# A change to a kernel

A Trainium2 kernel in raw Bass. Each change is traced through the code before it is run; then its result is given, and at the end why.

## The inputs

From the reference program:

~~~python
D_MODEL = 1024
BATCH = 1
SEQ = 256
DEPTH = 2
N_MIXERS = 2
N_POOL_GROUPS = 4
POOL_GROUP = D_MODEL // N_POOL_GROUPS
POOL_WINDOWS = (2, 4, 8, 16)
N_HEADS = 16
QK_NOPE = 64
QK_ROPE = 32
V_HEAD = 64
Q_LORA = D_MODEL // 4
KV_LORA = D_MODEL // 8
ROPE_THETA = 10000.0
D_FF = 11 * D_MODEL // 4
Q_BLOCK = 128
EPS = 1e-6
N_MOD = 9
N_POOL_LAYERS = (DEPTH + 1) // 2
N_MLA_LAYERS = DEPTH // 2
ATTN_SCALE = (QK_NOPE + QK_ROPE) ** -0.5
DEPTH_2 = 1
CONV_DIM = 512
CONV_WIDTH = 3
NSA_HEADS = 8
NSA_KV_GROUPS = 2
NSA_HPG = NSA_HEADS // NSA_KV_GROUPS
NSA_HEAD_DIM = 64
NSA_DIM = NSA_HEADS * NSA_HEAD_DIM
CMP_LEN = 32
CMP_STRIDE = 16
CMP_HIDDEN = 256
SLC_LEN = 64
SLC_TOPN = 8
SLC_FORCE_BONUS = 1e6
WINDOW = 512
NSA_QBLOCK = 64
GDN_HEADS = 4
GDN_HEAD_DIM = 128
GDN_DIM = GDN_HEADS * GDN_HEAD_DIM
GDN_CONV = 4
GDN_CHUNK = 64
N_BRANCH = 3
BRANCH_DIM = 512
D_IN = 3 * CONV_DIM + NSA_DIM + 6 * NSA_KV_GROUPS * NSA_HEAD_DIM + 3 * NSA_HEADS + 4 * GDN_DIM + 2 * GDN_HEADS
def setup_inputs(seed=0):
    out = dict(first_inputs(seed))
    for name, value in second_inputs(seed + 1).items():
        if name != "x":
            out[name + "_2"] = value
    return out
def setup_inputs(seed=0):
    import zlib
    import numpy as np
    out = dict(_drawn_inputs(seed))
    spreads = {}
    factors = {'pool_b': 3.349,
     'mla_q_norm': 4.126,
     'norm_mix_2': 5.455,
     'nsa_qk_gain_2': 57.127,
     'cmp_pe_2': 64.0,
     'gdn_a_log_2': 3.159,
     'gdn_out_gain_2': 64.0,
     'b_gate_2': 24.499,
     'norm_ffn_2': 19.041,
     'b_router_group_2': 26.766,
     'b_router_expert_2': 57.524,
     'cmp_w1_2': 3.42,
     'cmp_w2_2': 3.11}
    for name, (base, spread) in spreads.items():
        noise = np.random.default_rng([zlib.crc32(name.encode()), seed]).standard_normal(out[name].shape)
        drawn = base * np.exp(spread * noise) if base else spread * noise
        out[name] = __import__('jax').numpy.asarray(drawn.astype(out[name].dtype))
    for name, factor in factors.items():
        out[name] = (out[name] * factor).astype(out[name].dtype)
    return out
~~~

## The kernel

This version passes the check below. Parts that the changes do not touch are left out, as marked.

~~~python
from contextlib import ExitStack
import concourse.bass as bass
from concourse import mybir
F32 = mybir.dt.float32
F32R = mybir.dt.float32r
ALU = mybir.AluOpType
ACT = mybir.ActivationFunctionType
AX = mybir.AxisListType
P = 128
S = 256
D = 1024
KT = D // P
TT = S // P
SLOT = KT * P
CHUNK = 3 * SLOT
RING = 6
EPS = 1e-6
DEPTH = 2
NF = 2816 // P
# ... lines 20 to 22 left out
NCMP = 15
# ... lines 24 to 33 left out
BASE = {}
# ... lines 35 to 38 left out
    BASE[_n] = _at
# ... lines 40 to 52 left out
def build(nc, stream, cols_d, ident_d, x_d, masks_d, out_d):
    ctx = ExitStack()
    with ctx:
        def sb(name, shape):
            return ctx.enter_context(nc.sbuf_tensor(name, shape, F32))
        names = {}
        def sem(name):
            if name not in names:
                names[name] = ctx.enter_context(nc.semaphore(name))
            return names[name]
        ring = sb("ring", [P, RING, CHUNK])
        X = sb("X", [P, KT, S])
        h_at = nc.sbuf_base
        H = sb("H", [P, KT, S])
# ... lines 67 to 73 left out
        modC = sb("modC", [P, DEPTH, 3, KT])
        silc = sb("silc", [P, KT])
        rstd = sb("rstd", [P, S])
        act = sb("act", [P, 2, S])
        sg = sb("sg", [P, 2, S])
        eps = sb("eps", [P, 1])
        st = sb("st", [P, 512])
        psA = ctx.enter_context(nc.psum_tensor("psA", [P, 4, 512], F32))
        psG = ctx.enter_context(nc.psum_tensor("psG", [P, 2, 512], F32))
        psS = ctx.enter_context(nc.psum_tensor("psS", [P, 2, 512], F32))
        ident, ones, before = cst[:, 0:P], cst[:, P:2 * P], cst[:, 2 * P:3 * P]
# ... lines 85 to 93 left out
        def chunk(n, a=0, b=CHUNK):
            return ring[:, n % RING, a:b]
        Y, SQ = tiles(0, 2), tiles(2, 2)
# ... lines 97 to 104 left out
        WG = [part(4 + 4 * b, 4).rearrange("p (h n) -> p h n", h=2) for b in range(2)]
        WD = [part(12 + 2 * b, 2).rearrange("p (h n) -> p h n", h=2) for b in range(3)]
        HP = part(18, 4).rearrange("p (h k s) -> p h k s", h=2, k=KT)
# ... lines 108 to 110 left out
        chunk_used, h_ready, x_ready = sem("chunk_used"), sem("h_ready"), sem("x_ready")
        full = [sem(f"chunk_full{j}") for j in range(RING)]
        def arrived(eng, n, i=0):
            if isinstance(i, int):
                eng.wait_ge(full[(n + i) % RING], 16 * ((n + i) // RING + 1))
            else:
                eng.wait_ge(full[n % RING], i * 16 // RING + 16 * (n // RING + 1))
        def take_over(eng, stage):
            arrived(eng, BASE[stage] - 1 + RING)
        class Chain:
            def __init__(self, eng, name):
                self.eng, self.name, self.n = eng, name, {}
            def link(self, ins, name=None):
                name = name or self.name
# ... lines 125 to 130 stand in the diff
                return (lambda k: modA[:, i, s, k:k + 1]), (lambda k: mod[:, i, 24 * s + k:24 * s + k + 1])
            name = "norm_mix" if n == 6 else "norm_ffn"
            return (lambda k: col(name, k)), None
        block = ctx.enter_context(nc.Block())
        @block.sync
        def _(sp):
            sp.dma_start(cols[:, :], cols_d).then_inc(sem("cols_in"), 16)
            sp.dma_start(cst[:, :], ident_d).then_inc(sem("cst_in"), 16)
            for j in range(RING):
                sp.dma_start(ring[:, j, :], stream[j, :, :]).then_inc(full[j], 16)
                if j == 2:
                    sp.dma_start(X[:, :, :], x_d).then_inc(sem("x_in"), 16)
            whole = NCHUNK // RING * RING
            with sp.Fori(1, NCHUNK // RING) as r:
                i = r * RING
                for j in range(RING):
                    sp.wait_ge(chunk_used, i + (j + 1 - RING))
                    sp.dma_start(ring[:, j, :], stream[bass.ds(i + j, 1), :, :].rearrange("o p n -> (o p) n")).then_inc(full[j], 16)
            for n in range(whole, NCHUNK):
                sp.wait_ge(chunk_used, n + 1 - RING)
                sp.dma_start(ring[:, n % RING, :], stream[n, :, :]).then_inc(full[n % RING], 16)
            sp.wait_ge(x_ready, 4 * 9)
            sp.dma_start(out_d, X[:, :, :]).then_inc(sem("out_written"), 16)
# ... lines 154 to 174 left out
        GT = st[:, 0:64].rearrange("p (t c) -> p t c", t=TT)
        GATE = st[:, 64:64 + 48].rearrange("p (t c) -> p t c", t=TT)
        NMAX = st[:, 120:124].rearrange("p (b t) -> p b t", b=2)
        SUM = st[:, 124:128].rearrange("p (b t) -> p b t", b=2)
        FAC = st[:, 128:132].rearrange("p (b t) -> p b t", b=2)
        BETA, GG, GC, EGC, KD, BG, GX = (st[:, 136 + 8 * i:144 + 8 * i] for i in range(7))
# ... lines 181 to 186 stand in the diff
        def unit_col(t, h, n):
            return t[:, n * GH + h:n * GH + h + 1]
        def per_unit(t, n):
            return t[:, n * GH:(n + 1) * GH][:, :, None].to_broadcast([P, GH, P])
# ... lines 191 to 267 left out
        def _(pe):
            def mm(out, lhsT, rhs, start, stop):
                return nc.tensor.matmul(out, lhsT, rhs, start=start, stop=stop, skip_group_check=True)
# ... lines 271 to 279 left out
            def first_ada(j):
# ... lines 281 to 288 left out
                last.then_inc(chunk_used, 1)
            def turn_ada(wide):
                pe.wait_ge(sem("ada_row"), 1 if wide else 2)
                m0, n, per, at = (0, 12, 4, 0) if wide else (12, 6, 2, 512)
                for m in range(n):
                    i, o = m // per, at + (m % per) * P
# ... lines 295 to 312 stand in the diff
                    pe.wait_ge(sem("lo_gu"), i + (t + 1))
                    if t >= 2:
                        pe.wait_ge(sem("act_ready"), i + (t - 1))
                    for u in range(2):
                        out = psG[:, t % 2, u * S:(u + 1) * S]
# ... lines 318 to 325 stand in the diff
                                              stop=(g == h == 0 and k == KT - 1))
                    last.then_inc(sem("gu_ready"), 1)
                def down(i, f, first=False, final=False):
                    t = t0 + f
                    pe.wait_ge(sem("lo_dn"), i + (t + 1))
                    pe.wait_ge(sem("act_ready"), i + (t + 1))
                    for m in range(KT):
                        for g, h in ((1, 0), (0, 1), (0, 0)):
                            last = mm(psA[:, m // 2, (m % 2) * S:(m % 2 + 1) * S],
# ... lines 335 to 341 stand in the diff
                if na:
                    with pe.Fori(0, na // RING) as g:
                        i = g * RING
# ... lines 345 to 359 left out
            def pool():
# ... lines 361 to 371 left out
                last.then_inc(chunk_used, 1)
            def mla():
# ... lines 374 to 471 left out
                for u in range(HEADS):
                    j = (u + 3) // 2
                    if u % 2 == 1 and j < HEADS // 2:
                        pe.wait_ge(sem("mla_kvout"), 8)
                        pe.wait_ge(sem("mla_q"), j)
                        if j in (2, 6):
                            pe.sem_inc(chunk_used, 1)
# ... lines 479 to 486 left out
                pe.sem_inc(chunk_used, 1)
                for m in range(KT):
# ... lines 489 to 494 left out
                    if s == 2 or m == KT - 1:
                        last.then_inc(chunk_used, 1)
            def hybrid():
                c = BASE["hyb"]
                take_over(pe, "hyb")
                def g_step(name, ins):
                    ins.then_inc(sem("gdn_pe"), 1)
# ... lines 502 to 507 left out
                def fill(s):
# ... lines 509 to 544 left out
                    if chunk_ends(s):
                        pe.sem_inc(chunk_used, 1)
# ... lines 547 to 553 left out
                def spread(out, rows, n, t):
                    return mm(out, ident[0:n, t:t + 1].to_broadcast([n, P]), rows, start=True, stop=True)
                arrived(pe, c)
# ... lines 557 to 563 stand in the diff
                fill(1)
                fill(2)
                pe.wait_ge(sem("msk_in"), 16)
# ... lines 567 to 822 left out
                for m in range(KT):
# ... lines 824 to 829 left out
                    if s == 2:
                        last.then_inc(chunk_used, 1)
                last.then_inc(sem("hyb_acc"), 1)
            def router():
                c = BASE["out"] + 2
                for t in range(TT):
# ... lines 836 to 842 stand in the diff
                    for k in range(KT):
                        last = nc.tensor.transpose(psA[:, 2 * t + k // 4, (k % 4) * P:(k % 4 + 1) * P],
                                                   H[:, k, t * P:(t + 1) * P], ident)
# ... lines 846 to 849 left out
                mm(psS[:, 0, E:2 * E], ones, ASG[:, 0, :], start=False, stop=True).then_inc(sem("rt_cnt"), 1)
                pe.wait_ge(sem("rt_max1"), 1)
                nc.tensor.transpose(psS[0:1, 0, 256:256 + P], blk(22)[:, 128:129], ident).then_inc(sem("rt_max1t"), 1)
# ... lines 853 to 855 left out
            def sparse():
# ... lines 857 to 870 left out
                def gate_up(r, p):
                    pe.wait_ge(sem("sp_xe"), r * 6 + 2 * (p + 1))
                    c = c0 + 8 * p
                    for u in range(2):
                        for k in range(KT):
                            for e in range(2):
                                g = (u * KT + k) * 2 + e
                                if g % 6 == 0:
                                    arrived(pe, c + g // 6, r * 24)
                                last = mm(psS[64 * e:64 * e + 64, u, :], XE[:, k, e * CAP:(e + 1) * CAP],
                                          half(c, g), start=(k == 0), stop=(k == KT - 1))
                                if g % 6 == 5:
                                    last.then_inc(chunk_used, 1)
                    last.then_inc(sem("sp_gu"), 1)
# ... lines 885 to 889 left out
                def down(r, p):
                    pe.wait_ge(sem("sp_htout"), r * 3 + (p + 1))
                    c = c0 + 8 * p
                    for h in range(2):
                        if p < NP - 1 or not isinstance(r, int):
                            pe.wait_ge(sem("sp_xe"), r * 6 + (2 * (p + 1) + h + 1))
                        for f in range(FE):
                            for e in range(2):
# ... lines 898 to 902 left out
                                if g % 6 == 5:
                                    last.then_inc(chunk_used, 1)
# ... lines 905 to 941 left out
                scatter(0, NP - 1, final=True).then_inc(sem("moe_acc"), 1)
            def dense():
                c0, t0 = BASE["moe"], 4 * NF
# ... lines 945 to 958 left out
                def step(r, p):
# ... lines 960 to 962 left out
                    for j in range(8):
                        e, f = divmod(j, FE)
                        pe.wait_ge(sem("act_ready"), r * 24 + (n + j - 1))
# ... lines 966 to 970 left out
                        last.then_inc(sem("gu_ready"), 1)
                    pe.wait_ge(sem("act_ready"), r * 24 + (n + 8))
                    pe.sem_inc(chunk_used, 5)
                    for h in range(2):
                        for f in range(FE):
                            for e in range(2):
# ... lines 977 to 979 left out
                                for m in range(4 * h, 4 * h + 4):
                                    first = isinstance(r, int) and p == 0 and e == f == 0 and m % 2 == 0
# ... lines 982 to 984 left out
                                if g % 6 == 5:
                                    last.then_inc(chunk_used, 1)
# ... lines 987 to 990 left out
                pe.wait_ge(chunk_used, NCHUNK)
                pe.sem_inc(sem("moe_acc"), 1)
            pe.sem_inc(sem("down_done"), 1)
            pe.wait_ge(sem("silc_ready"), 1)
# ... lines 995 to 1004 stand in the diff
            pre_norm(1)
            pool()
            post_norm(1)
            pre_norm(2)
            ffn(NF, NF, 1, ADA[2], 4)
            post_norm(2)
# ... lines 1011 to 1031 left out
        def _(ac):
            A = nc.scalar.activation
            ch = Chain(ac, "act_step")
            def root(dst, ps, scale):
                A(dst, ps, ACT.Sqrt, bias=eps[:, 0:1], scale=scale).then_inc(sem("root_ready"), 1)
            def weight_parts(i, j, c, t, f):
                arrived(ac, c, j)
                if f >= 2:
# ... lines 1040 to 1073 stand in the diff
                    ac.wait_ge(sem("act_ready"), i + (t - 1))
                A(sg[:, t % 2, :], psG[:, t % 2, 0:S], ACT.Silu).then_inc(sem("silu_ready"), 1)
            def ffn(c0, t0, nf, na=0):
                def one(i, f):
                    silu(i, t0 + f)
                    ac.wait_ge(sem("hidden"), i + (t0 + f + 1))
                    A(AP[:, f % 2, 0, :], act[:, f % 2, :], ACT.Copy).then_inc(sem("hidden_hi"), 1)
# ... lines 1081 to 1095 left out
            def mla():
                ac.wait_ge(sem("mla_lat"), 1)
                A(LSQ[:, 0, :], psA[:, 0, 0:S], ACT.Square).then_inc(sem("mla_sq"), 1)
                ac.wait_ge(sem("mla_lat"), 2)
                A(KR, psA[:, 1, 0:S], ACT.Copy).then_inc(sem("mla_sq"), 1)
# ... lines 1101 to 1107 left out
                A(LSQ[:, 2, :], psA[:, 3, 0:S], ACT.Square).then_inc(sem("mla_sq"), 1)
# ... lines 1109 to 1111 left out
                for b in range(4):
                    ac.wait_ge(sem("mla_kv"), b + 1)
                    A(KH[0:64, 4 * b:4 * b + 4:2, :], psA[0:64, b, :].rearrange("p (a s) -> p a s", a=2),
                      ACT.Copy).then_inc(sem("mla_kvout"), 1)
# ... lines 1116 to 1120 left out
                def soft(h):
# ... lines 1122 to 1124 left out
                    for t in range(TT):
                        A(PB[:, h % 4, t * S:(t + 1) * S], psA[:, h % 4, t * S:(t + 1) * S], ACT.Exp,
                          bias=NMAX[:, h % 2, t:t + 1],
# ... lines 1128 to 1134 left out
                for u in range(HEADS):
# ... lines 1136 to 1140 left out
                    A(PTB[:, u % 4, :], psG[:, u % 2, :], ACT.Copy).then_inc(sem("mla_pt"), 1)
                    if (u % 2 == 0 and u) or u == HEADS - 1:
                        p = (u + 1) // 2 - 1 if u == HEADS - 1 else u // 2 - 1
                        ac.wait_ge(sem("mla_pv"), p + 1)
                        A(MO[:, p, :], psS[:, 1, 0:S], ACT.Copy).then_inc(sem("mla_o"), 1)
            def hybrid():
                def g_step(name, ins):
                    ins.then_inc(sem("gdn_act"), 1)
# ... lines 1149 to 1152 left out
                def high(s):
                    c, a = slot_at(s)
                    arrived(ac, c)
                    A(WS[s % 3][:, 0, :], chunk(c, a, a + SLOT), ACT.Copy).then_inc(sem("slot_hi"), 1)
# ... lines 1157 to 1162 left out
                def tick(s):
# ... lines 1164 to 1169 left out
                    if s in (5, 11):
                        dst, src = UK[:, s // 3 - 1:s // 3 + 1, :], pair(s)
                        A(dst[0:64], src[0:64], ACT.Copy)
                        A(dst[64:P, :, 0:S - 1], src[64:P, :, 1:S], ACT.Copy).then_inc(sem("u_act"), 1)
                    elif s in (17, 19):
                        A(UZ[:, s - 17:s - 15, :], pair(s), ACT.Silu).then_inc(sem("u_act"), 1)
                    elif s in (33, 35):
                        A(UQ[:, s - 33:s - 31, :], pair(s), ACT.Copy).then_inc(sem("u_act"), 1)
                    elif s in (37, 39):
                        A(UKV[:, s - 37:s - 35, :], pair(s), ACT.Copy).then_inc(sem("u_act"), 1)
# ... lines 1180 to 1182 left out
                    elif s in (24, 26, 30, 32):
                        t = (24, 26, 30, 32).index(s)
                        ac.wait_ge(sem("ya_ready"), t + 1)
                        A(BM[0][0][:, t, :], CY, ACT.Copy).then_inc(sem("branch_hi"), 1)
# ... lines 1187 to 1190 left out
                for s in range(3):
                    high(s)
                for k in range(KT):
# ... lines 1194 to 1200 stand in the diff
                after("gdn_dve", GD, "z")
                A(AL, col("a_log", 0, 4), ACT.Exp)
                ch.link(A(EGC, GX, ACT.Abs))
                ch.link(A(EGC, EGC, ACT.Exp, scale=-1.0))
                g_step("ln", A(EGC, EGC, ACT.Ln, bias=ones[:, 0:1]))
# ... lines 1206 to 1237 left out
                for lev in range(1, 7):
                    for y in range(2):
                        ac.wait_ge(sem("gdn_p1"), 2 * lev - 1 + y)
                        A(blk(16)[:, 512 * y:512 * y + 512], psA[:, y, :], ACT.Copy).then_inc(sem("gdn_p1out"), 1)
# ... lines 1242 to 1284 left out
                A(BM[2][0], YG, ACT.Copy).then_inc(sem("branch_hi"), 1)
# ... lines 1286 to 1299 left out
                def copy(p):
# ... lines 1301 to 1304 left out
                    rows, w = (NCMP, S) if y == 0 else (P, 384)
                    A(NPTB[p % 2][0:rows, 0:768].rearrange("p (g s) -> p g s", g=2)[:, :, 0:w],
                      psS[0:rows, 0:2, 0:w], ACT.Copy).then_inc(sem("nsa_pt"), 1)
                def outcome(t):
                    ac.wait_ge(sem("nsa_pv"), 3 * t + 3)
                    A(BM[1][0][:, t, :], psG[:, 1, 0:S], ACT.Copy).then_inc(sem("branch_hi"), 1)
# ... lines 1311 to 1326 left out
            def router():
                ac.wait_ge(sem("rt_htok"), 1)
                A(HTOK.rearrange("p t (b n) -> p (t b) n", b=2), psA[:, :, :], ACT.Copy).then_inc(sem("htok_out"), 1)
# ... lines 1330 to 1332 left out
            def sparse():
                for b in range(NP // 2):
                    ac.wait_ge(sem("sp_gtps"), b + 1)
                    A(SELGT[:, b * 512:(b + 1) * 512], psG[:, b % 2, :], ACT.Copy).then_inc(sem("sp_gt"), 1)
                with ac.Fori(0, NP) as p:
# ... lines 1338 to 1340 left out
                    A(HT.rearrange("p f s -> p (f s)"), psS[:, 0, :], ACT.Copy).then_inc(sem("sp_htout"), 1)
            def dense():
                for j in range(NP):
                    ac.wait_ge(sem("dn_ps"), j + 1)
                    A(GB[:, j * 512:(j + 1) * 512], psG[:, j % 2, :], ACT.Copy).then_inc(sem("dn_bc"), 1)
                with ac.Fori(0, E * FE, 2) as i:
                    silu(i, 4 * NF)
                    silu(i, 4 * NF + 1)
            ac.wait_ge(sem("cols_in"), 16)
# ... lines 1350 to 1371 stand in the diff
            router()
            ac.wait_ge(sem("rt_flag"), 1)
            n = ac.value_load(most[0:1, 0:1], min_val=0, max_val=S)
# ... lines 1375 to 1380 left out
        def _(ve):
# ... lines 1382 to 1384 left out
            def ada(g0, c, j, g=0):
# ... lines 1386 to 1400 left out
                ve.sem_inc(chunk_used, 1)
            def weight_parts(i, c, t, f):
                ve.wait_ge(sem("hi_gu"), i + (t + 1))
                V.tensor_tensor(WG[f % 2][:, 1, :], chunk(c, 0, 2 * SLOT), WG[f % 2][:, 0, :],
                                ALU.subtract).then_inc(sem("lo_gu"), 1)
                ve.wait_ge(sem("hi_dn"), i + (t + 1))
                V.tensor_tensor(WD[f % 3][:, 1, :], chunk(c, 2 * SLOT, CHUNK), WD[f % 3][:, 0, :],
                                ALU.subtract).then_inc(sem("lo_dn"), 1)
                ve.wait_ge(sem("lo_gu"), i + (t + 1))
                ve.wait_ge(sem("lo_dn"), i + (t + 1))
                ve.sem_inc(chunk_used, 1)
            def mod_out(layer, a, n):
                link(V.tensor_tensor(mod[:, layer, a:a + n], psS[:, 1, 0:n],
                                     col("ada_b", 72 * layer + a, n), ALU.add))
                for s in range(3):
                    for q, out in ((1, modA), (2, modC)):
                        end = 24 * s + 8 * q + 8
                        if a < end <= a + n:
                            link(V.scalar_tensor_tensor(out[:, layer, s, :], mod[:, layer, end - 8:end], 1.0,
                                                        col("norm_g", 48 * layer + 16 * s + 8 * (q - 1), 8),
                                                        ALU.add, ALU.mult))
                            if q == 2 and s != 1:
                                link(V.tensor_scalar(out[:, layer, s, :], out[:, layer, s, :], 0.5, None, ALU.mult))
            roots = Chain(ve, "root_used")
            def root(dst):
# ... lines 1426 to 1467 stand in the diff
                    if b < 3:
                        scaled(b + 1)
                    ve.wait_ge(sem("y_scaled"), 4 * n + b + 1)
                    V.tensor_tensor(X[:, 2 * b:2 * b + 2, :], X[:, 2 * b:2 * b + 2, :], Y[:, 2 * b:2 * b + 2, :],
                                    ALU.add).then_inc(x_ready, 1)
                ve.wait_ge(x_ready, 4 * n + 8)
            def ffn(c0, t0, nf, na=0, g0=0):
                def hidden(i, f):
                    ve.wait_ge(sem("silu_ready"), i + (t0 + f + 1))
                    V.tensor_tensor(act[:, f % 2, :], sg[:, f % 2, :], psG[:, f % 2, S:2 * S],
                                    ALU.mult).then_inc(sem("hidden"), 1)
                def low(i, f):
                    ve.wait_ge(sem("hidden_hi"), i + (t0 + f + 1))
                    V.tensor_tensor(AP[:, f % 2, 1, :], act[:, f % 2, :], AP[:, f % 2, 0, :],
                                    ALU.subtract).then_inc(sem("act_ready"), 1)
# ... lines 1483 to 1502 left out
            def sparse():
# ... lines 1504 to 1522 left out
                def ys(p):
                    ve.wait_ge(sem("sp_dn"), p + 1)
                    V.tensor_copy(YS[:, 0:512], psG[:, 0, :]).then_inc(sem("sp_ys"), 1)
                    ve.wait_ge(chunk_used, p * 8 + (BASE["moe"] + 8))
                    V.tensor_copy(YS[:, 512:1024], psG[:, 1, :]).then_inc(sem("sp_ys"), 1)
# ... lines 1528 to 1534 left out
            def dense():
# ... lines 1536 to 1538 left out
                with ve.Fori(0, NP) as p:
                    for j in range(8):
# ... lines 1541 to 1546 left out
                        V.tensor_tensor(HD[:, j, :], sg[:, t % 2, :], psG[:, t % 2, S:2 * S],
                                        ALU.mult).then_inc(sem("act_ready"), 1)
# ... lines 1549 to 1576 left out
                        last.then_inc(sem("y_ready"), 1)
# ... lines 1578 to 1580 left out
            def mla():
# ... lines 1582 to 1606 left out
                def largest(h):
                    ve.wait_ge(sem("mla_score"), h + 1)
                    negate_max(psA[:, h % 4, :].rearrange("p (t s) -> p t s", t=2), h, "mla_max")
                def scaled(h):
                    ve.wait_ge(sem("mla_exp"), 2 * h + 2)
                    link(V.reciprocal(FAC[:, h % 2, :], SUM[:, h % 2, :]))
                    for t in range(TT):
                        last = V.tensor_scalar(PB[:, h % 4, t * S:(t + 1) * S], PB[:, h % 4, t * S:(t + 1) * S],
                                               FAC[:, h % 2, t:t + 1], None, ALU.mult)
                    last.then_inc(sem("mla_p"), 1)
# ... lines 1617 to 1626 left out
            def hybrid():
                def g_step(name, ins, wait=True):
                    ins.then_inc(sem("gdn_dve"), 1)
                    if wait:
                        ve.wait_ge(sem("gdn_dve"), GD[name])
# ... lines 1632 to 1845 left out
                V.tensor_tensor(BM[2][1], YG, BM[2][0], ALU.subtract).then_inc(sem("branch_lo"), 1)
# ... lines 1847 to 1855 left out
                def largest(p):
                    t, y = PAIRS[p]
                    ve.wait_ge(sem("nsa_score"), p + 1)
                    if p >= 2:
                        ve.wait_ge(sem("nsa_tr"), p - 1)
                    buf, top = NPB[p % 2], TP[p % 2]
                    for g in range(2):
                        slope = 2.0 ** (-(g * 4 + t + 1))
                        x, w = buf[:, 384 * g:384 * g + 384], (2 * NCMP if y == 0 else 384)
                        nd = MK[:, M_OK + 2:M_OK + 2 + w] if y == 0 else MK[:, M_ND:M_ND + w]
                        link(V.scalar_tensor_tensor(x[:, 0:w], nd, slope, psA[:, 2 * (p % 2) + g, 0:w],
                                                    ALU.mult, ALU.add))
                        if y == 0:
                            last = V.tensor_reduce(top[:, 2 * g:2 * g + 2],
                                                   x[:, 0:w].rearrange("p (t s) -> p t s", t=2), AX.X, ALU.max)
                        else:
                            V.tensor_reduce(top[:, 2 * g + 1:2 * g + 2], x[:, 0:S], AX.X, ALU.max)
                            last = V.tensor_reduce(top[:, 2 * g:2 * g + 1], x[:, S:384], AX.X, ALU.max)
                    link(last)
                    link(V.tensor_scalar(NM[p % 2], top, -1.0, None, ALU.mult), "nsa_max")
                def scaled(p):
                    t, y = PAIRS[p]
                    ve.wait_ge(sem("nsa_exp"), p + 1)
                    f = FC[p % 2]
                    link(V.reciprocal(f, SM[p % 2]))
                    gate = GATE[:, :, y * 8 + t:y * 8 + t + 5:4].rearrange("p i g -> p g i")
                    f3 = f.rearrange("p (g i) -> p g i", g=2)
                    link(V.tensor_tensor(f3, f3, gate, ALU.mult))
                    for g in range(2):
                        for i in range(TT):
                            a, w = (i * NCMP, NCMP) if y == 0 else ((0, S) if i else (S, P))
                            x = NPB[p % 2][:, 384 * g + a:384 * g + a + w]
                            last = V.tensor_scalar(x, x, f[:, 2 * g + i:2 * g + i + 1], None, ALU.mult)
                    link(last, "nsa_p")
                def outcome_low(t):
                    ve.wait_ge(sem("branch_hi"), 6 + t)
                    V.tensor_tensor(BM[1][1][:, t, :], psG[:, 1, 0:S], BM[1][0][:, t, :], ALU.subtract)\
# ... lines 1893 to 1903 stand in the diff
                outcome_low(3)
                for s in range(71, NFILL):
                    tick(s)
# ... lines 1907 to 1912 left out
            def router():
# ... lines 1914 to 1926 left out
                Z = w[:, 640:656].rearrange("p (i t o) -> p i t o", i=8, t=2)
                for i in range(32):
                    V.memset(W32[:, i:i + 1], float(32 - i))
# ... lines 1930 to 1936 stand in the diff
                    link(V.tensor_reduce(Z[:, best], src, AX.X, ALU.max))
                    link(V.tensor_tensor(out, src, Z[:, best].to_broadcast([P, 2, n]), ALU.is_equal))
                    link(V.tensor_tensor(out, out, weights[:, None, :].to_broadcast([P, 2, n]), ALU.mult))
                    link(V.tensor_reduce(Z[:, 7], out, AX.X, ALU.max))
                    link(V.tensor_tensor(out, out, Z[:, 7].to_broadcast([P, 2, n]), ALU.is_equal))
# ... lines 1942 to 1973 left out
            V.memset(eps[:, :], EPS)
            ve.wait_ge(sem("cols_in"), 16)
            link(V.memset(st[:, :], 0.0))
            V.memset(ONE8[:, 7:8], 1.0)
            V.memset(HALVES[0:64, 10:11], 1.0)
# ... lines 1979 to 1985 stand in the diff
            ffn(BASE["ffn0"], 0, NF, ADA[1], 1)
            ve.wait_ge(sem("ada_sum"), 8)
            mod_out(0, 18, 54)
            post_norm(0, (sem("down_done"), NF + 1), 0, 0)
# ... lines 1990 to 1996 stand in the diff
            mod_out(1, 0, 54)
            post_norm(2, (sem("down_done"), 2 * NF + 1), 0, 2)
            pre_norm(3, 2)
            ffn(BASE["ffn2"], 2 * NF, NF, ADA[3], 7)
            ve.wait_ge(sem("ada_sum"), 16)
            mod_out(1, 54, 18)
            post_norm(3, (sem("down_done"), 3 * NF + 1), 1, 0)
# ... lines 2004 to 2008 left out
            post_norm(5, (sem("down_done"), 4 * NF + 1), 1, 2)
# ... lines 2010 to 2021 left out
        def _(po):
            po.wait_ge(sem("gdn_act"), GA["gt"])
# ... lines 2024 to 2071 left out
        both = up.transpose(3, 1, 2, 0, 4).reshape(NF, P, 2 * SLOT)
# ... lines 2073 to 2094 left out
    both = np.concatenate([np.concatenate([plain] + rope), np.concatenate(rope + [plain])], axis=1) * MLA_SCALE
# ... lines 2096 to 2214 left out
~~~

## The check

Each version is built for the chip and then run in the instruction-level simulator with its race detector on. The run must end, and the outputs must be finite and agree with the reference within bounds. A version can fail by a data race, a semaphore race, a deadlock, NaN or inf, wrong values, a read of memory that it has not written, or a refusal by the build. The simulator fills memory that was never written with NaN and refuses most reads of bytes that still belong to an earlier tile. The race detector takes semaphore waits and drains, with what follows from them, as order. Queue order serves between TensorE's matmuls and transposes, except in the row-tile case below; on another engine it does not order a compute instruction's write after an earlier compute instruction's read, whatever the distance. It also counts as data races, when nothing orders them, two engines on one PSUM bank and 32-partition quadrant, reads included; two matmuls from different row tiles of one tiling mode into one bank and quadrant; and two Pool instructions in which different Q7 cores both read or both write the same 16 partitions, the cores being counted from each operand's start partition. A wait on an engine's compute instruction covers its earlier compute instructions. Most reads of SBUF or PSUM bytes last written under another tensor's name are refused, padding included.

## Change 1, to the kernel above

~~~diff
--- before.py
+++ after.py
@@ -125,6 +125,10 @@
                 self.n[name] = self.n.get(name, 0) + 1
                 ins.then_inc(sem(name), 1)
                 self.eng.wait_ge(sem(name), self.n[name])
+        def norm_at(n, post):
+            return 2 * n + 1 if post else min(2 * n, n + 6)
+        def norm_rows(post):
+            return psS[:, 0 if post else 1, S:2 * S]
         def pre_cols(n):
             if n < 6:
                 i, s = divmod(n, 3)
@@ -181,6 +185,7 @@
         AL = st[:, 200:204]
         TOP = st[:, 216:220].rearrange("p (b t) -> p b t", b=2)
         RL = st[:, 208:216]
+        RC = st[:, 400:464]
         ONE8, HALVES = st[:, 224:239], st[:, 240:262]
         NM, SM, FC, TP = ([st[:, a + 4 * b:a + 4 * b + 4] for b in range(2)] for a in (264, 272, 280, 288))
         RKC, KCSQ = st[:, 300:300 + 2 * NCMP], st[:, 332:332 + 2 * NCMP]
@@ -295,18 +300,35 @@
                     last = mm(psS[:, 1, m0 + m:m0 + m + 1], ADR[0:96, o:o + P], ident[0:96, 32 * i:32 * i + 1],
                               start=True, stop=True)
                 last.then_inc(sem("ada_sum"), 1)
-            def pre_norm(n):
+            def squares(k, post, first, final):
+                for g in range(4):
+                    last = mm(psS[32 * g:32 * g + 32, 0 if post else 1, 0:64], ones[:, 0:32],
+                              SQ[:, k, 64 * g:64 * g + 64], start=first, stop=final)
+                return last
+            def spread(n, post):
+                pe.wait_ge(sem("norm_inv"), norm_at(n, post) + 1)
+                for g in range(4):
+                    last = mm(norm_rows(post)[:, 64 * g:64 * g + 64], ident[:, 32 * g:32 * g + 1].to_broadcast([P, P]),
+                              RC, start=(g == 0), stop=True)
+                last.then_inc(sem("norm_row"), 1)
+            def pre_sums(n):
                 for k in range(KT):
                     if k % 2 == 0:
                         pe.wait_ge(sem("pre_sq"), 4 * n + k // 2 + 1)
-                    last = mm(psS[:, 0, 0:S], ones, SQ[:, k, :], start=(k == 0), stop=(k == KT - 1))
+                    last = squares(k, False, k == 0, k == KT - 1)
                 last.then_inc(sem("pre_sum"), 1)
+            def pre_norm(n):
+                pre_sums(n)
+                spread(n, False)
             def post_norm(n):
-                for k in range(KT):
-                    if k % 2 == 0:
-                        pe.wait_ge(sem("post_sq"), 4 * n + k // 2 + 1)
-                    last = mm(psS[:, 0, 0:S], ones, SQ[:, k, :], start=(k == 0), stop=(k == KT - 1))
+                for i, k in enumerate((0, 1, 2, 3, 4, 5, 6, 7) if n == 1 else (0, 1, 2, 3, 6, 7, 4, 5)):
+                    if n != 1 and k == 6:
+                        pe.wait_ge(sem("post_sq_ve"), n - (n > 1) + 1)
+                    elif k % 2 == 0:
+                        pe.wait_ge(sem("post_sq"), 3 * n + (n > 1) + k // 2 + 1)
+                    last = squares(k, True, i == 0, i == KT - 1)
                 last.then_inc(sem("post_sum"), 1)
+                spread(n, True)
             def ffn(t0, nf, layer, na=0, g0=0):
                 def gate_up(i, f):
                     t = t0 + f
@@ -318,8 +340,6 @@
                         w = WG[f % 2][:, :, u * SLOT:(u + 1) * SLOT]
                         for terms in (((1, 0), (0, 1)), ((0, 0),)):
                             for k in range(KT):
-                                if isinstance(i, int) and f == 0 and u == 0:
-                                    pe.wait_ge(sem("h_lo"), 8 * layer + k + 1)
                                 for g, h in terms:
                                     last = mm(out, w[:, g, k * P:(k + 1) * P], HP[:, h, k, :],
                                               start=(u == 0 and k == 0 and g == 1),
@@ -335,7 +355,31 @@
                                       WD[f % 3][:, g, m * P:(m + 1) * P], AP[:, t % 2, h, :],
                                       start=(first and m % 2 == 0 and g == 1), stop=final and g == h == 0)
                     last.then_inc(sem("down_done"), 1)
-                gate_up(0, 0)
+                def first_gate_up():
+                    w = WG[0]
+                    def term(u, g, h, k):
+                        return mm(psG[:, t0 % 2, u * S:(u + 1) * S], w[:, g, u * SLOT + k * P:u * SLOT + (k + 1) * P],
+                                  HP[:, h, k, :], start=(u == 0 and k == 0 and g == h == 0),
+                                  stop=(k == KT - 1 and (g, h) == ((0, 1) if u == 0 else (1, 0))))
+                    pe.wait_ge(sem("hi_gu"), t0 + 1)
+                    if t0 >= 2:
+                        pe.wait_ge(sem("act_ready"), t0 - 1)
+                    for k in range(KT):
+                        pe.wait_ge(sem("h_hi"), 8 * layer + k + 1)
+                        for u in range(2):
+                            term(u, 0, 0, k)
+                    pe.wait_ge(sem("lo_first"), layer + 1)
+                    for k in range(KT):
+                        term(0, 1, 0, k)
+                    for k in range(KT):
+                        pe.wait_ge(sem("h_lo"), 8 * layer + k + 1)
+                        for u in range(2):
+                            term(u, 0, 1, k)
+                    pe.wait_ge(sem("lo_gu"), t0 + 1)
+                    for k in range(KT):
+                        last = term(1, 1, 0, k)
+                    last.then_inc(sem("gu_ready"), 1)
+                first_gate_up()
                 gate_up(0, 1)
                 down(0, 0, first=True)
                 whole = (nf - 2) // RING * RING
@@ -557,7 +601,7 @@
                 for t in range(TT):
                     for k in range(KT):
                         pe.wait_ge(h_ready, 8 * 6 + k + 1)
-                        last = mm(psS[:, 1, t * 32:(t + 1) * 32], H[:, k, t * P:(t + 1) * P],
+                        last = mm(psS[:, 0, t * 32:(t + 1) * 32], H[:, k, t * P:(t + 1) * P],
                                   chunk(c, k * 32, k * 32 + 32), start=(k == 0), stop=(k == KT - 1))
                 g_step("small", last)
                 fill(0)
@@ -836,7 +880,7 @@
                     for k in range(KT):
                         pe.wait_ge(h_ready, 8 * 7 + k + 1)
                         a = 2 * SLOT + k * 36
-                        last = mm(psS[:, 1, t * 36:(t + 1) * 36], H[:, k, t * P:(t + 1) * P],
+                        last = mm(psS[:, 0, t * 36:(t + 1) * 36], H[:, k, t * P:(t + 1) * P],
                                   chunk(c, a, a + 36), start=(k == 0), stop=(k == KT - 1))
                 last.then_inc(chunk_used, 1)
                 for t in range(TT):
@@ -995,10 +1039,11 @@
             for j in range(4):
                 first_ada(j)
                 if j == 2:
-                    pre_norm(0)
+                    pre_sums(0)
             turn_ada(True)
             for j in range(4, 6):
                 first_ada(j)
+            spread(0, False)
             turn_ada(False)
             ffn(0, NF, 0, ADA[1], 1)
             post_norm(0)
@@ -1040,34 +1085,53 @@
                     ac.wait_ge(sem("down_done"), i + (t - 1))
                 A(WG[f % 2][:, 0, :], chunk(c, 0, 2 * SLOT), ACT.Copy).then_inc(sem("hi_gu"), 1)
                 A(WD[f % 3][:, 0, :], chunk(c, 2 * SLOT, CHUNK), ACT.Copy).then_inc(sem("hi_dn"), 1)
+            def norm_root(post):
+                A(RC, psS[:, 0 if post else 1, 0:64], ACT.Sqrt, bias=eps[:, 0:1], scale=1.0 / D)\
+                    .then_inc(sem("norm_root"), 1)
+            def high_gate_up(c):
+                arrived(ac, c)
+                A(WG[0][:, 0, :], chunk(c, 0, 2 * SLOT), ACT.Copy).then_inc(sem("hi_gu"), 1)
+            def high_down(c):
+                A(WD[0][:, 0, :], chunk(c, 2 * SLOT, CHUNK), ACT.Copy).then_inc(sem("hi_dn"), 1)
             def pre_norm(n, layer=None):
                 for b in range(4):
                     ac.wait_ge(x_ready, 4 * n + b + 1)
                     A(SQ[:, 2 * b:2 * b + 2, :], X[:, 2 * b:2 * b + 2, :], ACT.Square).then_inc(sem("pre_sq"), 1)
+                ac.wait_ge(sem("pre_sum"), n + 1)
+                norm_root(False)
                 if n == 0:
-                    ac.wait_ge(sem("pre_sum"), 1)
-                    root(rstd[:, :], psS[:, 0, 0:S], 1.0 / D)
                     for j, w in ((3, 512), (5, 256)):
                         ac.wait_ge(chunk_used, j + 1)
                         A(ADR[0:96, 512 * (j // 4):512 * (j // 4) + w], psA[0:96, j // 4, 0:w], ACT.Copy)\
                             .then_inc(sem("ada_row"), 1)
+                    high_gate_up(BASE["ffn0"])
                 if layer is not None:
-                    weight_parts(0, 0, BASE[f"ffn{layer}"], NF * layer, 0)
-                if n:
-                    ac.wait_ge(sem("pre_sum"), n + 1)
-                    root(rstd[:, :], psS[:, 0, 0:S], 1.0 / D)
-                if layer is not None:
+                    high_down(BASE[f"ffn{layer}"])
                     shift = pre_cols(n)[1]
                     for k in range(KT):
                         ac.wait_ge(h_ready, 8 * n + k + 1)
                         A(HP[:, 0, k, :], H[:, k, :], ACT.Identity, bias=shift(k)).then_inc(sem("h_hi"), 1)
                     weight_parts(0, 0, BASE[f"ffn{layer}"] + 1, NF * layer + 1, 1)
-            def post_norm(n):
-                for b in range(4):
-                    ac.wait_ge(sem("y_ready"), 4 * n + b + 1)
-                    A(SQ[:, 2 * b:2 * b + 2, :], Y[:, 2 * b:2 * b + 2, :], ACT.Square).then_inc(sem("post_sq"), 1)
+            def post_norm(n, done, i, s, layer=None):
+                A(st[:, 470:471], eps[:, 0:1], ACT.Sqrt)
+                if n != 1:
+                    ac.wait_ge(*done)
+                for b in range(4 if n == 1 else 3):
+                    if n == 1:
+                        ac.wait_ge(sem("y_ready"), b + 1)
+                    y = Y[:, 2 * b:2 * b + 2, :].rearrange("p k s -> p (k s)") if n == 1 else psA[:, b, :]
+                    A(SQ[:, 2 * b:2 * b + 2, :].rearrange("p k s -> p (k s)"), y, ACT.Square)\
+                        .then_inc(sem("post_sq"), 1)
                 ac.wait_ge(sem("post_sum"), n + 1)
-                root(rstd[:, :], psS[:, 0, 0:S], 1.0 / D)
+                norm_root(True)
+                if n != 1:
+                    for k in range(2, 6):
+                        last = A(Y[:, k, :], psA[:, k // 2, (k % 2) * S:(k % 2 + 1) * S], ACT.Copy,
+                                 scale=modC[:, i, s, k:k + 1])
+                        if k % 2 == 1:
+                            last.then_inc(sem("y_mod"), 1)
+                if layer is not None:
+                    high_gate_up(BASE[f"ffn{layer}"])
             def silu(i, t):
                 ac.wait_ge(sem("gu_ready"), i + (t + 1))
                 if t >= 2:
@@ -1194,7 +1258,7 @@
                     ac.wait_ge(h_ready, 8 * 6 + k + 1)
                     A(HY[:, 0, k, :], H[:, k, :], ACT.Copy).then_inc(sem("hy_hi"), 1)
                 after("gdn_pe", GP, "small")
-                g_step("gt", A(GT, psS[:, 1, 0:64].rearrange("p (t c) -> p t c", t=2), ACT.Copy))
+                g_step("gt", A(GT, psS[:, 0, 0:64].rearrange("p (t c) -> p t c", t=2), ACT.Copy))
                 after("gdn_act", GA, "gt")
                 A(GATE, GT[:, :, 0:24], ACT.Sigmoid)
                 g_step("sig", A(BETA.rearrange("p (t h) -> p t h", t=2), GT[:, :, 24:28], ACT.Sigmoid))
@@ -1350,22 +1414,22 @@
             A(silc[:, :], col("c", 0, 8), ACT.Silu).then_inc(sem("silc_ready"), 1)
             pre_norm(0, 0)
             ffn(BASE["ffn0"], 0, NF, ADA[1])
-            post_norm(0)
+            post_norm(0, (sem("down_done"), NF + 1), 0, 0)
             pre_norm(1)
-            post_norm(1)
+            post_norm(1, None, 0, 1, 1)
             pre_norm(2, 1)
             ffn(BASE["ffn1"], NF, NF, ADA[2])
-            post_norm(2)
+            post_norm(2, (sem("down_done"), 2 * NF + 1), 0, 2, 2)
             pre_norm(3, 2)
             ffn(BASE["ffn2"], 2 * NF, NF, ADA[3])
-            post_norm(3)
+            post_norm(3, (sem("down_done"), 3 * NF + 1), 1, 0)
             nc.scalar.dma_start(MK, masks_d).then_inc(sem("msk_in"), 16)
             pre_norm(4)
             mla()
-            post_norm(4)
+            post_norm(4, (chunk_used, BASE["mla"] + 7), 1, 1, 3)
             pre_norm(5, 3)
             ffn(BASE["ffn3"], 3 * NF, NF)
-            post_norm(5)
+            post_norm(5, (sem("down_done"), 4 * NF + 1), 1, 2)
             pre_norm(6)
             hybrid()
             pre_norm(7)
@@ -1426,42 +1490,81 @@
                 n = roots.n.get("root_used", 0) + 1
                 ve.wait_ge(sem("root_ready"), n)
                 roots.link(V.reciprocal(dst, dst))
+            def inverse(n, post):
+                ve.wait_ge(sem("norm_root"), norm_at(n, post) + 1)
+                V.reciprocal(RC, RC).then_inc(sem("norm_inv"), 1)
+            def inverse_there(n, post):
+                ve.wait_ge(sem("norm_row"), norm_at(n, post) + 1)
+            def low_first(layer):
+                ve.wait_ge(sem("hi_gu"), NF * layer + 1)
+                V.tensor_tensor(WG[0][:, 1, 0:SLOT], chunk(BASE[f"ffn{layer}"], 0, SLOT), WG[0][:, 0, 0:SLOT],
+                                ALU.subtract).then_inc(sem("lo_first"), 1)
+            def low_second(layer):
+                c = BASE[f"ffn{layer}"]
+                V.tensor_tensor(WG[0][:, 1, SLOT:2 * SLOT], chunk(c, SLOT, 2 * SLOT), WG[0][:, 0, SLOT:2 * SLOT],
+                                ALU.subtract).then_inc(sem("lo_gu"), 1)
+                ve.wait_ge(sem("hi_dn"), NF * layer + 1)
+                V.tensor_tensor(WD[0][:, 1, :], chunk(c, 2 * SLOT, CHUNK), WD[0][:, 0, :],
+                                ALU.subtract).then_inc(sem("lo_dn"), 1)
+                ve.wait_ge(sem("lo_first"), layer + 1)
+                ve.wait_ge(sem("lo_dn"), NF * layer + 1)
+                ve.sem_inc(chunk_used, 1)
             def pre_norm(n, layer=None):
                 if layer is not None and n:
-                    weight_parts(0, BASE[f"ffn{layer}"], NF * layer, 0)
+                    low_first(layer)
                 if n:
-                    root(rstd[:, :])
+                    inverse(n, False)
+                inverse_there(n, False)
+                rows = norm_rows(False)
                 scale, shift = pre_cols(n)
                 if layer is not None or shift is None:
                     for k in range(KT):
-                        V.scalar_tensor_tensor(H[:, k, :], X[:, k, :], scale(k), rstd[:, :],
+                        V.scalar_tensor_tensor(H[:, k, :], X[:, k, :], scale(k), rows,
                                                ALU.mult, ALU.mult).then_inc(h_ready, 1)
                 else:
                     for b in range(2):
                         link(V.tensor_tensor(H[:, 4 * b:4 * b + 4, :], X[:, 4 * b:4 * b + 4, :],
-                                             rstd[:, None, :].to_broadcast([P, 4, S]), ALU.mult))
+                                             rows[:, None, :].to_broadcast([P, 4, S]), ALU.mult))
                         for k in range(4 * b, 4 * b + 4):
                             V.tensor_scalar(H[:, k, :], H[:, k, :], scale(k), shift(k),
                                             ALU.mult, ALU.add).then_inc(h_ready, 1)
                 if n == 0:
-                    weight_parts(0, BASE["ffn0"], 0, 0)
+                    low_first(0)
                 if layer is not None:
                     for k in range(KT):
                         ve.wait_ge(sem("h_hi"), 8 * layer + k + 1)
                         V.scalar_tensor_tensor(HP[:, 1, k, :], H[:, k, :], shift(k), HP[:, 0, k, :],
                                                ALU.add, ALU.subtract).then_inc(sem("h_lo"), 1)
+                    low_second(layer)
                     weight_parts(0, BASE[f"ffn{layer}"] + 1, NF * layer + 1, 1)
-            def post_norm(n, done, layer, s, from_acc=True):
-                if from_acc:
+            def post_norm(n, done, layer, s):
+                y4 = Y[:, 6:8, :].rearrange("p k s -> p (k s)")
+                m = n - (n > 1)
+                if n != 1:
                     ve.wait_ge(*done)
-                    for b in range(4):
-                        V.tensor_copy(Y[:, 2 * b:2 * b + 2, :], psA[:, b, :].rearrange("p (a s) -> p a s", a=2))\
-                            .then_inc(sem("y_ready"), 1)
-                root(rstd[:, :])
+                    link(V.tensor_copy(y4, psA[:, 3, :]))
+                    link(V.tensor_tensor(SQ[:, 6:8, :], Y[:, 6:8, :], Y[:, 6:8, :], ALU.mult), "post_sq_ve")
+                    ve.wait_ge(sem("post_sq"), 3 * n + (n > 1) + 1)
+                    for k in range(2):
+                        last = V.tensor_scalar(Y[:, k, :], psA[:, 0, k * S:(k + 1) * S], modC[:, layer, s, k:k + 1],
+                                               None, ALU.mult)
+                    link(last)
+                inverse(n, True)
+                if n != 1:
+                    for k in (6, 7):
+                        last = V.tensor_scalar(Y[:, k, :], Y[:, k, :], modC[:, layer, s, k:k + 1], None, ALU.mult)
+                    link(last)
+                inverse_there(n, True)
                 def scaled(b):
-                    for k in range(2 * b, 2 * b + 2):
-                        last = V.scalar_tensor_tensor(Y[:, k, :], Y[:, k, :], modC[:, layer, s, k:k + 1],
-                                                      rstd[:, :], ALU.mult, ALU.mult)
+                    if n == 1:
+                        for k in range(2 * b, 2 * b + 2):
+                            last = V.scalar_tensor_tensor(Y[:, k, :], Y[:, k, :], modC[:, layer, s, k:k + 1],
+                                                          norm_rows(True), ALU.mult, ALU.mult)
+                    else:
+                        if b in (1, 2):
+                            ve.wait_ge(sem("y_mod"), 2 * m + b)
+                        last = V.tensor_tensor(Y[:, 2 * b:2 * b + 2, :], Y[:, 2 * b:2 * b + 2, :],
+                                               norm_rows(True)[:, None, :].to_broadcast([P, 2, S]), ALU.mult)
                     last.then_inc(sem("y_scaled"), 1)
                 scaled(0)
                 for b in range(4):
@@ -1893,11 +1996,11 @@
                         .then_inc(sem("branch_lo"), 1)
                 largest(0)
                 for p in range(11):
+                    scaled(p)
+                    largest(p + 1)
                     tick(48 + 2 * p)
                     if p and p % 3 == 0:
                         outcome_low(p // 3 - 1)
-                    scaled(p)
-                    largest(p + 1)
                     tick(49 + 2 * p)
                 scaled(11)
                 tick(70)
@@ -1930,7 +2033,7 @@
                 for i in range(4):
                     V.memset(W4[:, i:i + 1], float(4 - i))
                 ve.wait_ge(chunk_used, BASE["out"] + 3)
-                rt = psS[:, 1, 0:72].rearrange("p (t c) -> p t c", t=2)
+                rt = psS[:, 0, 0:72].rearrange("p (t c) -> p t c", t=2)
                 b36 = col("b_rt", 0, 36)[:, None, :].to_broadcast([P, 2, 36])
                 link(V.tensor_tensor(LGT, rt, b36, ALU.add))
                 def first_max(src, weights, out, best, n):
@@ -1979,7 +2082,7 @@
             V.memset(HALVES[64:P, 11:12], 1.0)
             ve.wait_ge(sem("x_in"), 16)
             ve.sem_inc(x_ready, 4)
-            root(rstd[:, :])
+            inverse(0, False)
             ve.wait_ge(sem("ada_sum"), 2)
             mod_out(0, 0, 18)
             pre_norm(0, 0)
@@ -1990,7 +2093,7 @@
             pre_norm(1)
             ve.wait_ge(h_ready, 16)
             pool()
-            post_norm(1, None, 0, 1, from_acc=False)
+            post_norm(1, None, 0, 1)
             pre_norm(2, 1)
             ffn(BASE["ffn1"], NF, NF, ADA[2], 4)
             ve.wait_ge(sem("ada_sum"), 14)
~~~

### Trace

1. Hunks in order.
- New `norm_at` and `norm_rows`: pre norms use psS bank 1, post norms bank 0, rows in columns 256:512.
- `RC = st[:, 400:464]`.
- PE: `squares` (four column tiles), `spread`, `pre_sums`, new `post_norm` order. Semaphores norm_root, norm_inv, norm_row, post_sq_ve.
- `gate_up` loses its h_lo wait. `first_gate_up` is added with h_hi, lo_first, h_lo, lo_gu.
- Hybrid "small" and router logits move from psS bank 1 to bank 0, with their readers.
- `pre_norm(0)` is split around the ada steps.
- ACT: `norm_root`, `high_gate_up`, `high_down`, and a `post_norm` that reads psA directly, writes Y 2..5 and incs y_mod.
- DVE: `inverse`, `low_first`, `low_second`, `pre_norm`, `post_norm`.
- Hybrid DVE: `scaled(p)` and `largest(p + 1)` move ahead of `tick(48 + 2 * p)`.

2. Norm arithmetic. `squares` puts sums of tokens 64g..64g+63 on partitions 32g..32g+31, columns 0:64. The four quadrants fill all 128 partitions, so RC is fully written. `spread` uses `ident[:, 32 * g:32 * g + 1]` broadcast, so output row m, column c is RC[32g, c]. That is token 64g+c, as wanted.

3. Is the start flag right? In `squares` each g starts its own quadrant, and the Trainium skill's PSUM page says the bits are cleared per bank and quadrant. In `spread` only g=0 starts. It clears the bank's bits in all quadrants, and g=1..3 find clear bits and overwrite. Column starts 0/32/64/96 are legal tile positions. All four tiles use the full row range, so there is no row-tile clash.

4. `norm_at` counts. pre 0,1,..,5 give 0,2,..,10; post 0..5 give 1,3,..,11; pre 6 gives 12; pre 7 gives min(14,13)=13. The final `x_ready, 4 * 9` is 4 at the start, 24 from six post norms and 8 from hybrid and moe. No further post norm exists, so the counts are dense.

5. RC ownership. ACT writes, DVE inverts after norm_root, PE reads after norm_inv. The next `norm_root` waits for a later pre_sum or post_sum on PE, which covers the spread's reads. The DVE memset of all of `st` is linked before `ve.sem_inc(x_ready, 4)`, and ACT squares wait on x_ready, so the first RC write follows it. Apart from that memset, column 470 is written only in `post_norm`, from the written `eps`. Other uses of st 400..470 in omitted lines cannot be checked; none of the printed slices reaches them.

6. Bank 1 at the start. `pre_sums(0)` fills 0:64 and ACT reads it in `norm_root(False)`. `turn_ada(True)` overwrites columns 0:12 only after `ada_row` >= 1, and ACT incs ada_row after `norm_root`. `spread(0, False)` waits norm_inv 1, given by DVE's `inverse(0, False)`, which needs only norm_root. The spread's start clears bits but not data, so ada columns 0:12 survive. DVE reads them after ada_sum 2, when both turns are done. There is no cycle and no overlap.

7. Can later PE work hit bank 1 while DVE reads rows? In ffn stages `first_gate_up` waits h_lo to 8*layer+8, which DVE gives after all row reads. Hybrid "small" starts at h_ready 49 while DVE still reads bank 1; it now writes bank 0, and so does the router. The readers `GT` and `rt` moved too. The router's later `mm(psS[:, 0, E:2 * E]...)` uses ASG; the lines that produce ASG and start that group are left out, though ASG follows from the logits that DVE reads first.

8. Post semaphores. post_sq: n=0 gives 3, n=1 gives 4 (total 7), n=2 starts at 7 = 3*2+1, n=3 at 10. PE for n=0, order 0,1,2,3,6,7,4,5: waits 1, 2, then post_sq_ve 1, then 3. For n=2: 8, 9, ve 2, 10. For n=1: 4..7. ACT's y_ready wait for n=1 is b+1, and only pool now raises y_ready before it among printed lines. y_mod: n=2 has m=1, waits 3 and 4, and ACT has reached 2+2. All agree.

9. Bank conflicts on psA. ACT squares banks 0,1,2 while DVE copies bank 3. DVE turns to bank 0 only after the first post_sq of this norm. ACT then reads banks 1 and 2 only (k 2..5), while DVE's k 0,1 are in bank 0. Disjoint. The next PE writers of psA follow norm_inv for DVE, and the next pre_sq for ACT.

10. Does ACT read modC too early? modC[:,0,0] is written by `mod_out(0, 18, 54)`, since end=24 lies in (18,72]. DVE does this before `post_norm(0)`; its post_sq_ve reaches PE, and ACT waits post_sum before the scaled copies. Ordered. A [P,1] scale on ACT is a legal pointer operand.

11. Y and SQ. DVE's Y 6,7 are linked through the copy, square and scale; Y 0,1 are linked before `inverse`. ACT's Y 2..5 arrive through y_mod before `scaled(1)` and `scaled(2)`. `tensor_tensor` has one PSUM input only. ACT now writes SQ directly after `done` rather than after y_ready. Printed ffn code places nothing in parts 0..3; the ada scratch is left out.

12. Weights. `high_gate_up` raises hi_gu to NF*layer+1 after post_sum, when PE and DVE have finished the old contents of WG[0]. `low_first` waits exactly that count. `low_second` raises lo_gu and lo_dn once, then waits lo_dn, which covers the earlier lo_gu, before `chunk_used`. ACT's reads are covered by hi_gu and hi_dn. For layer 0, hi_gu comes before ACT waits on h_ready, and DVE produces h_ready before waiting hi_gu, so no cycle forms.

13. `first_gate_up`. First issue is u=0,k=0 with start, clearing the whole bank; u=1 then overwrites its own columns. Terms per u: (0,0), (1,0), (0,1), all eight k. Operands: HP high after h_hi, WG low half 0 after lo_first, HP low after h_lo, low half 1 after lo_gu. For t0=22 and t0=44 the bank is free by act_ready t0-1, e.g. 21 for t0=22. Complete and ordered.

14. `post_norm(4, (chunk_used, BASE["mla"] + 7), ...)`. DVE's matching call is left out. The next chunk_used increment is DVE's `low_second` for ffn3, long after this wait, so the count cannot be met by another increment. The full count in mla is not visible.

15. Hybrid reorder: can `largest(p + 1)` wait on PE work that needs `tick(48 + 2 * p)`? It waits nsa_score p+2 and nsa_tr p. ACT primes three slots and WS has three buffers, which suggests a tick prepares slot s+3. Then fill 51+2p needs the moved tick, two fills beyond that iteration's own. PE's order is left out, so no cycle can be shown. `outcome_low(0)` at p=3 still precedes `scaled(4)`.

16. Weighing. Every printed count, bank and operand closes. The riskiest new access is ACT reading psA and modC beside DVE; it is closed by `ve.wait_ge(sem("post_sq"), 3 * n + (n > 1) + 1)` and by post_sum after post_sq_ve. The reorder in step 15 and the hidden columns of `st` remain as residual risk. The forecast is a pass.

Verdict before the run: it passes the check (chance of passing: 77 in 100).

### Result

The version passed the check. It also gave the right result on a Trainium2 chip.

## Why change 1 passed

A near version failed with a data race:

~~~text
PsumBankConflict: PSUM bank conflict (core 0): PE WRITE(psS) and the earlier DVE READ(psS) both use PSUM bank 7, partitions 0-31, and nothing orders them: the earlier instruction is DVE instruction #806 and engine PE is only synchronized with DVE instructions through #799.
[cut]
~~~

From that version to this one:

~~~diff
--- before.py
+++ after.py
@@ -602,5 +602,5 @@
                     for k in range(KT):
                         pe.wait_ge(h_ready, 8 * 6 + k + 1)
-                        last = mm(psS[:, 1, t * 32:(t + 1) * 32], H[:, k, t * P:(t + 1) * P],
+                        last = mm(psS[:, 0, t * 32:(t + 1) * 32], H[:, k, t * P:(t + 1) * P],
                                   chunk(c, k * 32, k * 32 + 32), start=(k == 0), stop=(k == KT - 1))
                 g_step("small", last)
@@ -881,5 +881,5 @@
                         pe.wait_ge(h_ready, 8 * 7 + k + 1)
                         a = 2 * SLOT + k * 36
-                        last = mm(psS[:, 1, t * 36:(t + 1) * 36], H[:, k, t * P:(t + 1) * P],
+                        last = mm(psS[:, 0, t * 36:(t + 1) * 36], H[:, k, t * P:(t + 1) * P],
                                   chunk(c, a, a + 36), start=(k == 0), stop=(k == KT - 1))
                 last.then_inc(chunk_used, 1)
@@ -1259,5 +1259,5 @@
                     A(HY[:, 0, k, :], H[:, k, :], ACT.Copy).then_inc(sem("hy_hi"), 1)
                 after("gdn_pe", GP, "small")
-                g_step("gt", A(GT, psS[:, 1, 0:64].rearrange("p (t c) -> p t c", t=2), ACT.Copy))
+                g_step("gt", A(GT, psS[:, 0, 0:64].rearrange("p (t c) -> p t c", t=2), ACT.Copy))
                 after("gdn_act", GA, "gt")
                 A(GATE, GT[:, :, 0:24], ACT.Sigmoid)
@@ -2034,5 +2034,5 @@
                     V.memset(W4[:, i:i + 1], float(4 - i))
                 ve.wait_ge(chunk_used, BASE["out"] + 3)
-                rt = psS[:, 1, 0:72].rearrange("p (t c) -> p t c", t=2)
+                rt = psS[:, 0, 0:72].rearrange("p (t c) -> p t c", t=2)
                 b36 = col("b_rt", 0, 36)[:, None, :].to_broadcast([P, 2, 36])
                 link(V.tensor_tensor(LGT, rt, b36, ALU.add))
~~~

The easiest place to break is the overlap after `pre_norm(6)` and `pre_norm(7)`. With `shift` None, DVE runs eight `scalar_tensor_tensor` operations that read `norm_rows(False)`, psS bank 1, and raises `h_ready` after each. PE waits only `h_ready, 8 * 6 + k + 1` (or `8 * 7 + k + 1`), so its first matmul may run while DVE still reads the rows for k=1..7. The version passes because these matmuls write `psS[:, 0, ...]`.

The near version wrote them into `psS[:, 1, ...]`. With psA four banks and psG two, PSUM bank 7 is psS bank 1. The message says PE was synchronized with DVE through #799 while the read was #806: seven apart, as k=0 and k=7 are. The pair is likely hybrid's "small" matmul and the last row read of `pre_norm(6)`; the message does not name the lines, and the router has the same form.

Before the change, DVE read `rstd` in SBUF, which protected the same bank-1 writes. Bank 0's rows were last read in `post_norm(5)`, earlier on DVE than the `h_ready` increments PE waits on. The deciding rule, two engines on one bank and quadrant needing order, is in the message and on the Trainium skill's PSUM page, which gives it as a chip error.

The trace in hindsight. Step 7 decided it: hybrid "small" starts at `h_ready` 49 while DVE still reads bank 1, and the logits now go to bank 0. Step 4's eight `x_ready` increments from hybrid and moe, step 14's `chunk_used` count and step 15's guess about slot priming rest on left-out lines, as does part of step 5 on the columns of `st`. The pass settles for the simulator that the `tick` reorder does not deadlock, that the `chunk_used` wait is met without a race, and that `RC` is not overwritten harmfully. The chip result was right as well.

To carry over. When a row moves from SBUF into PSUM and DVE reads it over several instructions, check every PE write to that bank released by a per-piece semaphore: the first increment does not cover the later reads, even at disjoint columns.
